# A change to a kernel

A Trainium2 kernel in raw Bass. Each change is traced through the code before it is run; then its result is given, and at the end why.

## The inputs

From the reference program:

~~~python
D_MODEL = 1024
BATCH = 1
SEQ = 256
DEPTH = 1
CHUNK = 64
PLE_DIM = 256
EPS = 1e-6
D_SGU = 1024
SGU_BLOCK = 128
SGU_HEADS = 8
SGU_HEAD_DIM = D_SGU // SGU_HEADS
D_CONV = 1024
CONV_WIDTH = 31
D_POOL = 1024
POOL_WINDOWS = (2, 4, 8, 16)
POOL_GROUPS = len(POOL_WINDOWS)
POOL_GROUP_DIM = D_POOL // POOL_GROUPS
N_BRANCH = 3
D_IN = 2 * D_SGU + 2 * D_CONV + D_POOL + N_BRANCH * D_MODEL
SPLITS = (2 * D_SGU, 2 * D_SGU + 2 * D_CONV, 2 * D_SGU + 2 * D_CONV + D_POOL)
D_FF = -(-8 * D_MODEL // (3 * 256)) * 256
HEAD_DIM = 64
N_HEADS_DIL = 8
N_HEADS_SB = 8
D_DIL = N_HEADS_DIL * HEAD_DIM
D_SB = N_HEADS_SB * HEAD_DIM
D_MIX = D_DIL + D_SB
DILATION_PATTERNS = ((128, 1), (512, 4), (2048, 16))
SB_BLOCK = 128
N_GROUPS = 4
EXPERTS_PER_GROUP = 8
N_EXPERTS = N_GROUPS * EXPERTS_PER_GROUP
TOP_K = 2
D_FF_EXPERT = D_MODEL // 2
MOE_BLOCK = 128
NORM_EPS = 1e-6
_drawn_inputs = setup_inputs
def setup_inputs(seed=0):
    out = dict(first_inputs(seed))
    for name, value in second_inputs(seed + 1).items():
        if name != "x":
            out[name + "_2"] = value
    return out
def setup_inputs(seed=0):
    import zlib
    import numpy as np
    out = dict(_drawn_inputs(seed))
    spreads = {}
    factors = {'g_sgu_v': 3.193,
     'b_sgu_v': 8.0,
     'b_dw': 3.369,
     'b_conv_ln': 6.66,
     'b_ada_2': 3.798,
     'g_mix_2': 8.0,
     'g_dil_out_2': 8.0,
     'g_sb_out_2': 8.0,
     'g_ffn_2': 8.0,
     'g_final_2': 2.873}
    for name, (base, spread) in spreads.items():
        noise = np.random.default_rng([zlib.crc32(name.encode()), seed]).standard_normal(out[name].shape)
        drawn = base * np.exp(spread * noise) if base else spread * noise
        out[name] = __import__('jax').numpy.asarray(drawn.astype(out[name].dtype))
    for name, factor in factors.items():
        out[name] = (out[name] * factor).astype(out[name].dtype)
    return out
~~~

## The kernel

This version passes the check below. Parts that the changes do not touch are left out, as marked.

~~~python
from contextlib import ExitStack
import numpy as np
import concourse.bass as bass
from concourse import mybir
F32 = mybir.dt.float32
F32R = mybir.dt.float32r
I32 = mybir.dt.int32
ALU = mybir.AluOpType
ACTF = mybir.ActivationFunctionType
AX = mybir.AxisListType.X
T = 256
D = 1024
NFF = 22
NE = 32
EPS = 1e-6
WIN = (2, 4, 8, 16)
NRAW = 4
# ... lines 18 to 20 left out
def constants():
    p = np.arange(128)
    at, parts, n = {}, [], 0
    def put(name, a):
        nonlocal n
        a = np.asarray(a, np.float32).reshape(128, -1)
        at[name] = (n, a.shape[1])
        parts.append(a)
        n += a.shape[1]
    put("ident", np.eye(128))
    put("eps", np.full((128, 1), EPS))
    put("one", np.ones((128, 1)))
    put("zero", np.zeros((128, 1)))
    put("iota", np.tile(np.arange(1, 33)[None], (128, 1)))
    put("ones", np.ones((128, 128)))
    put("upto", p[:, None] >= p[None, :])
    put("before", p[:, None] < p[None, :])
    put("mean", np.full((128, 128), 1.0 / D))
    put("sgum", (p[:, None] // 64) <= (p[None, :] // 64))
    put("invc", np.tile(np.stack([1.0 / np.minimum(np.arange(1, 17), w) for w in WIN]).reshape(1, -1), (128, 1)))
    dist = np.concatenate([p[:, None] - p[None, :], p[:, None] + 128 - np.arange(256)[None, :]], 1)
    count = ((dist >= 0) & (dist <= 128)) * 1.0 + ((dist >= 0) & (dist % 4 == 0)) + ((dist >= 0) & (dist % 16 == 0))
    put("dist", np.where(count > 0, dist, 1e30))
    put("count", np.concatenate([count[:, o:o + 128].T for o in (0, 128, 256)], 1))
    sb = np.concatenate([np.where(p[:, None] < p[None, :], 0.0, -BIG), np.zeros((128, 128)),
                         np.where(p[:, None] < p[None, :], 0.0, -BIG)], 1)
    put("sbneg", sb)
    return np.concatenate(parts, 1), at
class Seq:
    def __init__(self, eng):
        self.eng, self.seen, self.count, self.latest = eng, {}, {}, None
    def wait_ge(self, sem, value):
        if value > self.seen.get(id(sem), 0):
            self.eng.wait_ge(sem, value)
            self.seen[id(sem)] = value
    def up(self, sem):
        n = self.count[id(sem)] = self.count.get(id(sem), 0) + 1
        self.latest = sem, n
        return sem
    def n(self, sem):
        return self.count.get(id(sem), 0)
# ... lines 62 to 64 left out
        self.source, self.half = source, half
# ... lines 66 to 75 left out
def stream_plan():
    units, first = [], {}
    def plan(stage, name, half, r=slice(None), c=slice(None)):
        first.setdefault(stage, len(units))
        units.append(Unit(lambda I: I[name][0].reshape(-1, I[name].shape[-1])[r, c], half))
    def whole(stage, name, a):
        plan(stage, name, by_columns, c=slice(a, a + 256))
    def rows_of(stage, name, a, n):
        for j in range(n):
            for i in range(2):
                plan(stage, name, by_rows, slice(512 * i, 512 * i + 512), slice(a + 512 * j, a + 512 * j + 512))
# ... lines 87 to 102 left out
    def ada_unit():
        j, half = ADA_ORDER[len(ada) // 2], len(ada) % 2
        ada.append(len(units))
        plan("ada", "w_ada_2", None, slice(512 * half, 512 * half + 512), slice(512 * j, 512 * j + 512))
    for n in range(4):
        conv_at.append(len(units))
# ... lines 109 to 114 left out
    for n in range(NFF // 2):
        ff_at.append(len(units))
# ... lines 117 to 120 left out
    for c in range(11):
        if c in (2, 4):
            ada_unit()
        wide_at.append(len(units))
        plan("wide", "w_ffn_out", by_rows, r=slice(256 * c, 256 * c + 256))
# ... lines 126 to 132 left out
        whole("w_out_2", "w_out_2", 256 * n)
    n_split = 0
    for v, u in enumerate(units):
        u.slot = (v - len(units)) % NRAW
        u.landed = 16 * (v // NRAW + 1)
        u.n = None
        if u.half:
            u.n, n_split = n_split, n_split + 1
    for a in range(len(units)):
        if units[a].half:
            before = [u for u in units[:a] if u.half and u.n == units[a].n - NSP]
            units[a].same = bool(before) and before[0].half is units[a].half
    return units, first, ada, ff_at, wide_at, conv_at
COLUMNS = (("g_mix_pre", 8), ("b_dw", 8), ("g_conv_ln", 8), ("b_conv_ln", 8), ("s_pool", 8), ("g_ffn_pre", 8),
           ("c_2", 8), ("g_mix_2", 8), ("g_ffn_2", 8), ("g_dil_out_2", 4), ("g_sb_out_2", 4), ("g_sgu_v", 8), ("b_sgu_v", 8),
           ("w_dw", 248), ("b_ada_2", 40))
N_COL = sum(n for _, n in COLUMNS)
EXPERT_WEIGHTS = []
for _x in range(NE + 1):
    if _x < NE:
# ... lines 153 to 158 stand in the diff
            return ctx.enter_context(nc.semaphore(name))
        ps = [ctx.enter_context(nc.psum_tensor(f"ps{i}", [128, 512], F32)) for i in range(8)]
        base = (nc.sbuf_base + 31) // 32 * 32
        def at(name, off, n, dt=F32, parts=128):
            assert base + 4 * (off + n) <= nc.sbuf_usable_end, (name, off, n)
            return nc.alloc_sbuf_tensor_at(name, [parts, n], dt, offset=base + 4 * off)[:, :]
        O_X, O_RAW, O_SPL, O_XA, O_XB, O_AR = 3456, 5504, 13696, 25984, 30080, 34176
        TOP = 57048
        e0 = const_at["iota"][0] + const_at["iota"][1]
        cst_w = max(o + n for o, n in const_at.values())
        CST = at("cst", 0, 2056)
        def c_(name):
            o, n = const_at[name]
            return CST[:, o:o + n]
        ident, ones, mean, iota = c_("ident"), c_("ones"), c_("mean"), c_("iota")
        before, upto = c_("before"), c_("upto")
        X = at("X", O_X, 2048).rearrange("p (t n) -> p t n", t=2)
        COL = at("COL", 2056, N_COL)
        SM = at("SM", 2440, 600)
        RAW = [at(f"raw{i}", O_RAW + 2048 * i, 2048) for i in range(NRAW)]
        SPH = [at(f"sph{i}", O_SPL + 4096 * i, 2048, F32R) for i in range(NSP)]
        SPLO = [at(f"spl{i}", O_SPL + 4096 * i + 2048, 2048, F32R) for i in range(NSP)]
        XA = tuple(k8(at(n, O_XA + 2048 * i, 2048, F32R)) for i, n in enumerate(("xah", "xal")))
        XB = tuple(k8(at(n, O_XB + 2048 * i, 2048, F32R)) for i, n in enumerate(("xbh", "xbl")))
# ... lines 183 to 188 left out
        def ar(off, n, k=None):
            ar_n[0] += 1
            v = at(f"ar{ar_n[0]}", O_AR + off, n)
            return v if k is None else v.rearrange("p (k n) -> p k n", k=k)
        units, first, ada_at, ff_at, wide_at, conv_at = stream_plan()
        G = ar(0, 6144, 24)
        CV = ar(6144, 8 * 286, 8)
        CVO = ar(8432, 2048, 8)
        U = ar(10480, 2048, 8)
        V = ar(12528, 2048, 2)
        ZP = ar(12528, 8 * 272, 8)
        ZC = ar(14704, 8 * 272, 8)
        TMP = ar(16880, 1024)
        ZB = ar(6144, 8 * 272, 8)
        WS, WST = ar(0, 1024), ar(1024, 1024)
        BSR, TAB = ar(2048, 1024), ar(3072, 1024)
        SQ = ar(10480, 2048, 8)
        ADA = ar(0, 6144)
# ... lines 207 to 209 left out
        GR = ar(10480, 1024)
        FF = [at(f"ff{p}", O_AR + 6144 + 5632 * p, NFF * 256, F32R).rearrange("p (k n) -> p k n", k=NFF)
              for p in range(2)]
        PR = ar(14704, 512, 2)
        PT = tuple(at(f"pt{p}", O_AR + 17904 + 512 * p, 512, F32R).rearrange("p (k n) -> p k n", k=2)
                   for p in range(2))
        PLE = at("ple", O_XA, 2048).rearrange("p (t n) -> p t n", t=2)
        GR2 = at("gr2", O_XA + 2048, 1024)
        TMPF = at("tmpf", O_XA + 3072, 1024)
# ... lines 219 to 221 left out
        QK = {kind: ar(6144 + 1024 * n, 1024, 4) for n, kind in enumerate(("qd", "kd", "qs", "ks"))}
        VV = {kind: at(kind, O_X + 1024 * n, 1024).rearrange("p (k n) -> p k n", k=2) for n, kind in enumerate(("vd", "vs"))}
        TMPA = at("tmpa", O_XA + 3072, 1024)
        LA = [ar(2048 + 1536 * n, 1536, 4) for n in range(2)]
        LB = [ar(10240 + 1536 * n, 1536, 4) for n in range(2)]
        LT = [ar(8192 - 2048 * n, 1536, 4) for n in range(2)]
        DG = ar(13312, 256)
        HF = ar(6144, 2048, 8)
        RD = [at(f"rd{n}", O_XA + 512 * n, 512) for n in range(2)]
        OSQ = {kind: at(f"osq_{kind}", O_XA + 2048 + 1024 * n, 1024) for n, kind in enumerate("ds")}
        ORS = {kind: c_(of)[:, 0:256] for kind, of in (("d", "sbneg"), ("s", "count"))}
        XAO = {kind: tuple(x[:, 4 * n:4 * n + 4, :] for x in XA) for n, kind in enumerate("ds")}
        XTO = ar(0, 2048, 8)
        XTN = k8(at("xtn", O_X, 2048))
        CW = at("cw", O_XA + 1024, 288).rearrange("p (k n) -> p k n", k=8)
        CWS = at("cws", O_XA + 1312, 36)
        SQA, SQ2 = ar(2048, 256), [ar(2304 + 256 * n, 256) for n in range(2)]
        HN = ar(1024, 2048, 2)
        w_out_units = [units[first["w_out_2"] + n] for n in range(4)]
        RING = [at(f"ring{n}", TOP - 4096 - 4096 * n, 4096) for n in range(2)]
        RING += [at("ring2", O_RAW, 4096), at("ring3", O_XB, 4096), at("ring4", O_RAW + 4096, 4096)]
# ... lines 243 to 258 stand in the diff
                      for i, n in enumerate(("AS", "RK", "WL")))
        FLAG = at("FLAG", 3384, 1, I32)
        SW = [ar(256 * n, 256) for n in range(2)]
        SE = [ar(512 + 256 * n, 256) for n in range(2)]
        SWT = [ar(6144 + 256 * n, 256) for n in range(2)]
        HS = [ar(6656 + 256 * n, 256) for n in range(2)]
        HE = [ar(10240 + 128 * n, 128) for n in range(2)]
        YP = [ar(8192 + 1024 * n, 1024) for n in range(2)]
        o_xg = (const_at["dist"][0] + 7) // 8 * 8
        XG = [k8(at("xg0", o_xg, 1024)), k8(ar(7168, 1024))]
        GFI = at("gfi", o_xg, 1024)
        JUNK, OUT = RING[4][:, 0:512], RING[5][:, 0:2048].rearrange("p (t n) -> p t n", t=2)
        row_at, NR = {}, 0
        for name, n in COLUMNS:
            row_at[name] = NR, n
            NR += n
        def col(name, k):
            a = row_at[name][0] + k
            return COL[:, a:a + 1]
        def tap(k, c):
            a = row_at["w_dw"][0] + k * 8 + c
            return COL[:, a:a + 1]
        blank, warmed = small(1), small(1)
        ss1, ss2, ss3 = small(2), small(2), small(2)
        ss6, sse3 = small(4), small(2)
        st, mv, nb = small(24), small(4), small(2)
        mu, rs = (mv.rearrange("p (t n) -> p t n", t=2)[:, :, i] for i in range(2))
        ss4 = [small(4), small(4)]
        ssp, sse = [small(2), small(2)], [small(2), small(2)]
        cond = small(8)
        MC = small(40)
        mx = small(16)
        mx3 = mx.rearrange("p (t h) -> p t h", t=2)
        rsx, CB = small(2), small(36)
        gm, gs = small(2), small(2)
        EX, G1 = small(10).rearrange("p (t g) -> p t g", t=2), small(8).rearrange("p (t g) -> p t g", t=2)
        TG = small(8).rearrange("p (t g) -> p t g", t=2)
        hot1, hot2, tmp32 = (small(64).rearrange("p (t g) -> p t g", t=2) for _ in range(3))
        w1, w2 = small(2), small(2)
        TMX = small(76).rearrange("p (t n) -> p t n", t=2)
        M8 = small(16).rearrange("p (t n) -> p t n", t=2)
        ixs = [small(2)]
        over, left = small(1), small(1)
        so4, so, soe = small(4), small(2), small(2)
        raw_sem = [sem(f"d_raw{i}") for i in range(NRAW)]
        slot_sem = [sem(f"d_slot{i}") for i in range(NS - NRAW)] + raw_sem
        d_x0, d_x1, d_idn, d_cst, d_col = (sem(n) for n in ("d_x0", "d_x1", "d_idn", "d_cst", "d_col"))
        d_ws, d_gmp, d_ada, d_gfp, d_p, d_wr, d_gfi, d_out = (sem(n) for n in (
            "d_ws", "d_gmp", "d_ada", "d_gfp", "d_p", "d_wr", "d_gfi", "d_out"))
        slot_sem += [d_gfp, d_wr]
        hi_ok, lo_ok, half_used = sem("hi_ok"), sem("lo_ok"), sem("half_used")
        parts = (("norm1", 8), ("mix", 4), ("pool", 8), ("conv", 4), ("merge", 4), ("p", 1), ("norm2", 8), ("x2", 4),
                 ("norm3", 4), ("heads_d", 2), ("heads_s", 2))
        part_at = {name: sum(n for _, n in parts[:i]) for i, (name, _) in enumerate(parts)}
        act_hi, act_lo = sem("act_hi"), sem("act_lo")
        x_ok = sem("x_ok")
        X1, X2, X3, X4 = 0, 8, 16, 24
        (n_mm, tile0_mm, wsum_mm, mix_mm, mean_mm, pool_mm, wide_mm, xt_mm, mc_mm, mr_mm, sb_mm,
         sbs_mm, sv_mm, di_mm, dt_mm, dv_mm, os_mm, xo_mm, cb_mm, ss_mm, rt_mm, hn_mm, rk_mm, ov_mm, xg_mm, gu_mm,
         turn_mm, down_mm, y0_mm, y_mm) = (
            sem(n) for n in (
            "n_mm tile0_mm wsum_mm mix_mm mean_mm pool_mm wide_mm xt_mm mc_mm mr_mm sb_mm sbs_mm sv_mm "
            "di_mm dt_mm dv_mm os_mm xo_mm cb_mm ss_mm rt_mm hn_mm rk_mm ov_mm xg_mm gu_mm turn_mm down_mm y0_mm y_mm "
            ).split())
        (warm_ok, nsq_ok, dg_ok, v_ok, sig_ok, vs_ok, u_ok, z_ok, g_ok, sq_ok, crs_ok, silu_ok, vnorm_ok, ple_ok, post_ok,
         cond_ok, ffa_ok, pg_ok, hfa_ok, qkv_ok, mr_ok, sbe_ok, die_ok, osq_ok, hs_ok,
         rs_ok, hn_ok, ex_ok, xga_ok, hsa_ok, fin_ok) = (
            sem(n) for n in (
            "warm_ok nsq_ok dg_ok v_ok sig_ok vs_ok u_ok z_ok g_ok sq_ok crs_ok silu_ok vnorm_ok ple_ok post_ok cond_ok "
# ... lines 328 to 330 left out
        (blank_ok, rv_ok, vst_ok, vn_ok, glu_ok, tap_ok, cs_ok, wst_ok, tab_ok, mix_ok, pools_ok, cc_ok, cn_ok,
         bra_ok, brc_ok, brb_ok, az_ok, ada_ok, ffm_ok, mc_ok, pg2_ok, hf_ok, sbm_ok, sbw_ok, dim_ok, lt_ok,
         od_ok, ors_ok, xo_ok, cw_ok, sqa_ok, rsv_ok, route_ok, rk_ok, wl_ok, se_ok, sw_ok, xgv_ok, hsm_ok, he_ok,
         swt_ok, ypv_ok, so_ok) = (
            sem(n) for n in (
            "blank_ok rv_ok vst_ok vn_ok glu_ok tap_ok cs_ok wst_ok tab_ok mix_ok pools_ok cc_ok cn_ok bra_ok "
            "brc_ok brb_ok az_ok ada_ok ffm_ok mc_ok pg2_ok hf_ok sbm_ok sbw_ok dim_ok lt_ok od_ok ors_ok xo_ok "
            "cw_ok sqa_ok rsv_ok route_ok rk_ok wl_ok se_ok sw_ok xgv_ok hsm_ok he_ok swt_ok ypv_ok so_ok "
            ).split())
        zero_ok = sem("zero_ok")
        bank_of, taken = {}, {}
        tile0 = {b: i + 1 for i, b in enumerate((s, j) for s, m in (("v", 2), ("w_out", 2), ("ple_gate", 2), ("vd", 1),
                                                                      ("vs", 1)) for j in range(m))}
        qkv_at = {"qs0": 1, "ks0": 2, "qs1": 3, "ks1": 4, "qd0": 5, "kd0": 6, "qd1": 7, "kd1": 8, "vd": 10, "vs": 12}
        ada_used = [4 * m + 4 + 2 * min(m // 2, 10) for m in range(len(ada_at))]
        N_ADA = ada_used[-1]
        PARTS = (0, 2, 1, 3)
        def x3(q):
            return X3 + 2 * PARTS.index(q) + 2
        def lead(n):
            return max(1, 2 * n)
        def behind(n):
            return min(2 * n + 3, NFF)
        def head(kind, h):
# ... lines 355 to 362 stand in the diff
            w = Seq(e)
            free = [[] for _ in range(8)]
            turn_at, held = [0], set()
            def bank(name):
                i = turn_at[0]
                while i in held:
                    i = (i + 1) % 8
                turn_at[0] = (i + 1) % 8
                bank_of[name] = i
                return i
            def claim(b):
                for s, n in free[b]:
                    w.wait_ge(s, n)
            def norm_tile(bb, n, tt, dg):
                w.wait_ge(dg_ok, 2 * n + tt + 1)
                for k in range(8):
                    o = (k % 2) * 256 + tt * 128
                    claim(bb[k // 2])
                    mm = e.matmul(ps[bb[k // 2]][:, o:o + 128], X[:, tt, k * 128:k * 128 + 128],
                                  dg[:, 128 * tt:128 * tt + 128], start=True, stop=True)
# ... lines 383 to 390 left out
            def fm_unit(v, name, xT, ready):
# ... lines 392 to 395 left out
                for h in range(2):
                    c = slice(h * 128, h * 128 + 128)
# ... lines 398 to 405 left out
            def tm_part(stage, n, outs, xT, ready, tiles, done):
                u, i = units[first[stage] + n], n % 2
                H, L = k4(SPH[u.n % NSP]), k4(SPLO[u.n % NSP])
                for h in range(2):
                    w.wait_ge(lo_ok, 2 * u.n + h + 1)
                    for tt in tiles:
                        c = slice(tt * 128, tt * 128 + 128)
# ... lines 413 to 440 left out
            def wide(v, bb, xT, start, stop, tiles=(0, 1)):
                u = units[v]
                H, L = k2(SPH[u.n % NSP]), k2(SPLO[u.n % NSP])
                for k in range(2):
                    w.wait_ge(lo_ok, 2 * u.n + k + 1)
                    for j in range(2 * tiles[0], 2 * tiles[-1] + 2):
                        cc, cn = slice((j // 2) * 128, (j // 2) * 128 + 128), slice((j % 2) * 512, (j % 2) * 512 + 512)
# ... lines 448 to 506 left out
            for n in range(12):
# ... lines 508 to 515 left out
                elif n == 10:
# ... lines 517 to 523 left out
            WP = RAW[u.slot].rearrange("p (g k n) -> p g k n", g=4, k=2)
            w.wait_ge(raw_sem[u.slot], u.landed)
# ... lines 526 to 539 left out
            taken["ada0"] = list(free[ab])
# ... lines 541 to 567 left out
            taken["ada"] = list(free[ab])
# ... lines 569 to 655 left out
            for n in range(4):
                turn_at[0] = gb[n]
                nb3.append(bank(("norm3", n)))
# ... lines 659 to 756 left out
            def out_part(n, ks, start, stop):
                u = units[first["w_out_2"] + n]
                H, L = k8(SPH[u.n % NSP]), k8(SPLO[u.n % NSP])
                for h in range(2):
# ... lines 761 to 765 left out
                    c = slice(h * 128, h * 128 + 128)
# ... lines 767 to 841 left out
            for tt in range(2):
                c = slice(tt * 128, tt * 128 + 128)
# ... lines 844 to 882 left out
                n = g % 2
                w.wait_ge(se_ok, 2 * g + 2)
                for i, k0 in enumerate((0, 4)):
                    b = bank(("xg", g, i))
                    claim(b)
                    w.wait_ge(hn_ok, 2 * i + 2)
                    for k in range(k0, k0 + 4):
                        for tt in range(2):
                            mm = e.matmul(ps[b][:, (k - k0) * 128:(k - k0) * 128 + 128],
                                          HN[:, tt, k * 128:k * 128 + 128], SE[n][:, tt * 128:tt * 128 + 128],
                                          start=(tt == 0), stop=(tt == 1))
                    mm.then_inc(w.up(xg_mm), 1)
                    free[b] = [(xga_ok if i else xgv_ok, 4 * g + 4)]
            def gate_up(x, quarters):
                g = x // 4
                if 0 in quarters:
                    b = bank(("gu", x))
                    claim(b)
                    held.add(b)
                b = bank_of["gu", x]
# ... lines 903 to 909 stand in the diff
                                      W[:, q // 2, k % 2, (q % 2) * 256:(q % 2) * 256 + 256], start=(k == 0),
                                      stop=(k == 7))
                    if k % 2:
                        mm.then_inc(w.up(gu_mm), 1)
                if 3 in quarters:
                    held.discard(b)
                    free[b] = [(hsm_ok, x + 1)]
            def turn(x):
                n, b = (x // 4) % 2, bank(("turn", x))
                claim(b)
                w.wait_ge(hsm_ok, x + 1)
                for j in range(2):
                    mm = e.transpose(ps[b][:, 64 * j:64 * j + 64], HS[x % 2][0:64, 128 * j:128 * j + 128],
                                     ident[0:64, 0:64])
                w.wait_ge(sw_ok, 2 * (x // 4) + 2)
                for tt in range(2):
                    o = tt * 128 + (x % 4) * 32
                    for q in range(4):
                        mm = e.matmul(ps[b][32 * q:32 * q + 32, 128 + 128 * tt:256 + 128 * tt], SW[n][:, o:o + 32], ident,
                                      start=True, stop=True)
                mm.then_inc(w.up(turn_mm), 1)
                free[b] = [(swt_ok, x + 1)]
            def down(x):
                bb = [bank(("dn", x, nn)) for nn in range(2)]
                w.wait_ge(he_ok, x + 1)
                for nn in range(2):
# ... lines 936 to 942 stand in the diff
                    mm.then_inc(w.up(down_mm), 1)
                    free[bb[nn]] = [(ypv_ok, 2 * x + nn + 1)]
            def scatter(x):
                w.wait_ge(swt_ok, x + 1)
                for nn in range(2):
                    w.wait_ge(ypv_ok, 2 * x + nn + 1)
                    for tt in range(2):
                        mm = e.matmul(ps[yb[tt * 2 + nn]][:, :], SWT[x % 2][:, tt * 128:tt * 128 + 128],
                                      YP[x % 2][:, nn * 512:nn * 512 + 512], start=False, stop=(x == NE - 1))
                        if x == NE - 1 or (nn and tt):
                            mm.then_inc(w.up(y_mm), 1)
            gather(0)
            for x in range(NE + 2):
                if x == 3:
                    b = bank("ov")
                    claim(b)
                    w.wait_ge(wl_ok, 2)
                    e.matmul(ps[b][:, 0:1], ones, over, start=True, stop=True).then_inc(w.up(ov_mm), 1)
                    free[b] = [(wl_ok, 3)]
                if x < NE:
# ... lines 963 to 965 left out
                if x == NE:
# ... lines 967 to 969 left out
                if x < NE:
                    gate_up(x, (2, 3))
                if 1 <= x < NE:
                    turn(x - 1)
                if 1 <= x <= NE:
                    down(x - 1)
                if x % 4 == 1 and x + 3 < NE:
                    gather(x // 4 + 1)
        split_order = [u for u in units if u.half]
        def next_split(v):
            return min(len(split_order), sum(u.half is not None for u in units[:v + 1]) + NSP - 1)
        def scalar(e):
# ... lines 982 to 987 left out
            def split_one():
                u = split_order[begun[0]]
                begun[0] += 1
                w.wait_ge(raw_sem[u.slot], u.landed)
                for h in range(2):
                    if u.n >= NSP:
                        w.wait_ge(half_used, 2 * (u.n - NSP) + (h + 1 if u.same else 2))
                    e.activation(u.half(SPH[u.n % NSP], h), u.half(RAW[u.slot], h), ACTF.Copy).then_inc(w.up(hi_ok), 1)
# ... lines 996 to 1015 left out
            e.dma_start(CST[:, 0:e0], I["cst"][:, 0:e0]).then_inc(d_idn, 16)
            e.dma_start(COL, I["col"]).then_inc(d_col, 16)
# ... lines 1018 to 1032 left out
            e.dma_start(WS, I["ws"]).then_inc(d_ws, 16)
            e.dma_start(BSR, I["b_sgu_s"].rearrange("a h i -> a (h i)")[0].partition_broadcast(128)).then_inc(d_ws, 16)
# ... lines 1035 to 1062 left out
            for n in range(4):
# ... lines 1064 to 1073 left out
                elif n > 1:
# ... lines 1075 to 1113 left out
            e.dma_start(PR.rearrange("p k n -> p (k n)"), I["pt"]).then_inc(d_p, 16)
# ... lines 1115 to 1131 left out
            e.dma_start(GR, I["g_mix_post"][0].partition_broadcast(128)).then_inc(d_gmp, 16)
# ... lines 1133 to 1169 left out
            e.dma_start(ADA[0:1, 5120:6144], I["b_ada_2"][:, 5120:6144]).then_inc(d_ada, 16)
# ... lines 1171 to 1182 left out
            for n in range(NFF // 2):
# ... lines 1184 to 1192 left out
                if n == 1:
                    own()
                    e.dma_start(GR2, I["g_ffn_post"][0].partition_broadcast(128)).then_inc(d_gfp, 16)
# ... lines 1196 to 1243 left out
            e.dma_start(WR.rearrange("p k n -> p (k n)"), I["wr"]).then_inc(d_wr, 16)
# ... lines 1245 to 1361 left out
            def gather(g):
                w.wait_ge(xg_mm, 2 * g + 2)
                if g >= 2:
                    w.wait_ge(gu_mm, 16 * (g - 1))
# ... lines 1366 to 1370 left out
            for x in range(NE + 2):
                if x < NE:
                    w.wait_ge(gu_mm, 4 * x + 4)
                    if x >= 2:
                        w.wait_ge(turn_mm, x - 1)
                    e.activation(HS[x % 2][0:64, :], ps[bank_of["gu", x]][0:64, 0:256], ACTF.Silu)\
                        .then_inc(w.up(hsa_ok), 1)
                if x % 4 == 1 and x + 3 < NE:
                    gather(x // 4 + 1)
                if x == 28:
                    w.wait_ge(gu_mm, 4 * x)
                    e.dma_start(GFI, I["g_final_2"].partition_broadcast(128)).then_inc(d_gfi, 16)
            warm(ACTF.Sqrt)
            def last_square(tt, nn):
                w.wait_ge(y_mm, NE + 2 * nn + tt)
                own()
                e.activation(JUNK, ps[bank_of["y", 2 * tt + nn]][:, :], ACTF.Square,
                             accum_out=so4[:, 2 * tt + nn:2 * tt + nn + 1]).then_inc(w.up(fin_ok), 1)
# ... lines 1389 to 1393 left out
            for tt, nn in ((0, 0), (1, 0), (0, 1)):
                last_square(tt, nn)
# ... lines 1396 to 1402 left out
        def vector(e):
# ... lines 1404 to 1425 left out
            def low_of(part, i, src, dst):
                k = slice(2 * i, 2 * i + 2)
# ... lines 1428 to 1431 left out
            def low_bank(part, i, b, dst):
                k = slice(2 * i, 2 * i + 2)
# ... lines 1434 to 1474 left out
            for tt in range(2):
                for nn in range(2):
                    own()
                    e.bn_stats(st[:, (tt * 2 + nn) * 6:(tt * 2 + nn) * 6 + 6],
                               V[:, tt, nn * 512:nn * 512 + 512]).then_inc(w.up(vst_ok), 1)
# ... lines 1480 to 1538 left out
            for g, (S_, width) in enumerate(zip((ZB, ZC, ZB, ZC), WIN)):
                k = slice(2 * g, 2 * g + 2)
# ... lines 1541 to 1580 left out
            def ada(m):
                u, j, name = units[ada_at[m]], ADA_ORDER[m // 2], "ada" if m > 1 else "ada0"
                w.wait_ge(raw_sem[u.slot], u.landed)
# ... lines 1584 to 1587 left out
                for i in range(4):
                    k, v = 4 * (m % 2) + i, k4(RAW[u.slot])[:, i, :]
                    own()
                    if k == 0 and j < 10:
                        e.tensor_scalar(acc, v, cond[:, 0:1], None, ALU.mult).then_inc(w.up(ada_ok), 1)
                        continue
# ... lines 1594 to 1614 left out
            def post_gain(p, stage, grow, j, X0):
                tt, c, f = j // 2, slice((j % 2) * 512, (j % 2) * 512 + 512), ps[bank_of[stage, j]][:, :]
# ... lines 1617 to 1623 left out
            def post_add(p, stage, tt, X0):
# ... lines 1625 to 1627 left out
                for nn in range(2):
                    c, f = slice(nn * 512, nn * 512 + 512), ps[bank_of[stage, 2 * tt + nn]][:, :]
# ... lines 1630 to 1668 left out
            def x2_low(tt):
                for half in range(2):
                    c = slice(128 * tt, 128 * tt + 128)
# ... lines 1672 to 1690 left out
            def gated_embedding(q):
                tt, c, v = q // 2, slice((q % 2) * 512, (q % 2) * 512 + 512), ps[bank_of["ple_gate", q]][:, :]
                w.wait_ge(pg_ok, PARTS.index(q) + 1)
# ... lines 1694 to 1697 left out
            def old(tt):
# ... lines 1699 to 1715 left out
            old(0)
# ... lines 1717 to 1725 left out
            old(1)
# ... lines 1727 to 1895 left out
            def gather(g):
                n = g % 2
                io = iota.unsqueeze(1).broadcast_to((128, 4, 32))
                if g >= 2:
                    w.wait_ge(gu_mm, 16 * (g - 1))
# ... lines 1901 to 1921 left out
            for x in range(NE + 2):
# ... lines 1923 to 1935 left out
                if x < NE:
# ... lines 1937 to 1939 left out
                    e.tensor_tensor(h[0:64, :], h[0:64, :], ps[bank_of["gu", x]][64:128, 0:256], ALU.mult)\
                        .then_inc(w.up(hsm_ok), 1)
                if 1 <= x <= NE:
                    y = x - 1
                    w.wait_ge(turn_mm, y + 1)
                    if y >= 2:
                        w.wait_ge(down_mm, 2 * y - 2)
# ... lines 1947 to 1953 left out
                    for nn in range(2):
                        c = slice(nn * 512, nn * 512 + 512)
                        w.wait_ge(down_mm, 2 * y + nn + 1)
                        own()
                        e.tensor_tensor(YP[y % 2][:, c], ps[bank_of["dn", y, nn]][:, :], GATE[:, c], ALU.mult)\
                            .then_inc(w.up(ypv_ok), 1)
                if x % 4 == 1 and x + 3 < NE:
                    gather(x // 4 + 1)
            w.wait_ge(d_gfi, 16)
            def last_gain(tt, nn, squares):
                c = slice(nn * 512, nn * 512 + 512)
                w.wait_ge(fin_ok, squares)
                if nn == 0:
# ... lines 1967 to 1970 left out
                e.tensor_tensor(OUT[:, tt, c], ps[bank_of["y", 2 * tt + nn]][:, :], GFI[:, c], ALU.mult)\
# ... lines 1972 to 1985 left out
            last_scale(1)
        def gpsimd(e):
            w = Seq(e)
            begun = [0]
            def split_one():
                u = split_order[begun[0]]
                begun[0] += 1
                for h in range(2):
                    w.wait_ge(hi_ok, 2 * u.n + h + 1)
                    e.tensor_tensor(u.half(SPLO[u.n % NSP], h), u.half(RAW[u.slot], h), u.half(SPH[u.n % NSP], h),
                                    ALU.subtract).then_inc(w.up(lo_ok), 1)
            split_one()
            e.memset(CV[:, :, 0:30], 0.0).then_inc(w.up(zero_ok), 1)
            while begun[0] < len(split_order):
                split_one()
        def sync(e):
            w = Seq(e)
            def load(a, b):
                for v in range(a, b):
                    u = units[v]
# ... lines 2006 to 2013 stand in the diff
                            w.wait_ge(lo_ok, 2 * old.n + 2)
                        elif v - NRAW in ada_at:
                            w.wait_ge(ada_ok, ada_used[ada_at.index(v - NRAW)])
                        else:
                            w.wait_ge(pool_mm, 4)
                    e.dma_start(RAW[u.slot], I["stream"][v]).then_inc(raw_sem[u.slot], 16)
            e.dma_start(X[:, 0, :], I["x"][0, 0:128, :]).then_inc(d_x0, 16)
            e.dma_start(X[:, 1, :], I["x"][0, 128:256, :]).then_inc(d_x1, 16)
            load(0, NRAW)
            e.dma_start(CST[:, e0:cst_w], I["cst"][:, e0:cst_w]).then_inc(d_cst, 16)
            load(NRAW, len(units))
            def raws_free(*raws):
# ... lines 2026 to 2036 stand in the diff
                elif n == 6:
                    w.wait_ge(dv_mm, 2)
                elif n == 8:
                    raws_free(0, 1)
                elif n == 10:
                    w.wait_ge(half_used, 2 * units[first["vs"] + 1].n + 2)
                elif n == 12:
                    w.wait_ge(sv_mm, 2)
                elif n == 13:
                    raws_free(2)
                elif n == 14:
                    raws_free(3)
                elif 15 <= n < 23:
# ... lines 2050 to 2062 stand in the diff
                    w.wait_ge(*((fin_ok, 7 + tt) if nn else (so_ok, 7 + 3 * tt)))
                    e.dma_start(out[0, 128 * tt:128 * tt + 128, c], OUT[:, tt, c]).then_inc(d_out, 16)
        with nc.Block() as block:
            block.tensor(tensor)
            block.scalar(scalar)
            block.vector(vector)
            block.gpsimd(gpsimd)
            block.sync(sync)
        general(nc, I, out, nc.values_load(FLAG[0:1, 0:1], min_val=0, max_val=1), d_out, HN, (MC[:, 32:40], MC[:, 24:32]),
                [bank_of["y", j] for j in range(4)], GATE, GFI, c_("eps"), ident, WL, RING, ps, (YP[1], k4(YP[0])))
        with nc.Block() as block:
            @block.sync
            def _(e):
                e.wait_ge(d_out, 64)
def general(nc, I, out, flag, d_out, HN, modulation, yb, gate, GFI, eps, ident, WL, ring, ps, room):
    TMP, HH = room
    HT, XS = k8(ring[4][:, 0:2048]), ring[4][:, 2048:4096].rearrange("p (t n) -> p t n", t=2)
    OUT, Y = (ring[i][:, 0:2048].rearrange("p (t n) -> p t n", t=2) for i in (5, 6))
    so, JUNK = ring[7][:, 0:2], ring[7][:, 1024:2048]
    half = [r[:, 2048 * i:2048 * i + 2048] for r in ring[0:3] for i in range(2)]
# ... lines 2083 to 2085 left out
    with ExitStack() as ctx:
# ... lines 2087 to 2089 left out
        with nc.If(flag > 0):
# ... lines 2091 to 2095 left out
                    eng.wait_ge(d_out, 64)
                @block.tensor
                def _(eng):
                    eng.wait_ge(s_x, 4)
                    for k in range(8):
                        for tt in range(2):
                            o = (k % 2) * 256 + tt * 128
                            mm = eng.transpose(ps[k // 2][:, o:o + 128], HN[:, tt, k * 128:k * 128 + 128], ident)
                    mm.then_inc(s_t, 1)
                @block.vector
                def _(eng):
                    for j in range(4):
                        eng.tensor_copy(XS[:, j // 2, (j % 2) * 512:(j % 2) * 512 + 512], ps[yb[j]][:, :]).then_inc(s_x, 1)
                    eng.wait_ge(s_t, 1)
                    for k in range(8):
                        eng.tensor_scalar(HT[:, k, :], ps[k // 2][:, (k % 2) * 256:(k % 2) * 256 + 256], gain[:, k:k + 1],
                                          shift[:, k:k + 1], ALU.mult, ALU.add)
            nc.all_engine_barrier()
            with nc.Fori(0, NE) as x:
                with nc.Block() as block:
# ... lines 2116 to 2124 stand in the diff
                        eng.wait_ge(s_0, 32)
                        eng.wait_ge(s_1, 32)
                        for f in range(4):
                            for n in range(2):
                                for k in range(8):
                                    mm = eng.matmul(ps[f][:, n * 256:n * 256 + 256],
                                                    S[k // 2][:, n, k % 2, f * 128:f * 128 + 128], HT[:, k, :],
                                                    start=(k == 0), stop=(k == 7))
                            mm.then_inc(s_pe, 1)
                        eng.wait_ge(s_d, 32)
                        eng.wait_ge(s_dve, 4)
                        for j in range(4):
                            for k in range(4):
                                mm = eng.matmul(ps[4 + j][:, :], HH[:, k, (j // 2) * 128:(j // 2) * 128 + 128],
                                                W[j % 2][:, k, :], start=(k == 0), stop=(k == 3))
                            mm.then_inc(s_pe, 1)
                    @block.scalar
                    def _(eng):
                        for f in range(4):
                            eng.wait_ge(s_pe, f + 1)
                            eng.activation(TMP[:, f * 256:f * 256 + 256], ps[f][:, 0:256], ACTF.Silu).then_inc(s_act, 1)
                    @block.vector
                    def _(eng):
# ... lines 2148 to 2151 left out
                        for j in range(4):
                            y = Y[:, j // 2, (j % 2) * 512:(j % 2) * 512 + 512]
                            eng.wait_ge(s_pe, 5 + j)
                            eng.scalar_tensor_tensor(out=y, in0=ps[4 + j][:, :], scalar=WL[:, j // 2, bass.ds(x, 1)],
# ... lines 2156 to 2173 left out
                @block.scalar
                def _(eng):
                    for tt in range(2):
                        eng.wait_ge(s_v, 3 + tt)
                        if tt:
                            eng.wait_ge(s_n, 2)
                        eng.activation(JUNK, XS[:, tt, :], ACTF.Square, accum_out=so[:, tt:tt + 1]).then_inc(s_n, 1)
                        eng.wait_ge(s_n, 2 * tt + 1)
                        eng.activation(so[:, tt:tt + 1], so[:, tt:tt + 1], ACTF.Sqrt, bias=eps, scale=1.0 / D)\
                            .then_inc(s_n, 1)
                @block.sync
                def _(eng):
                    for tt in range(2):
                        eng.wait_ge(s_v, 2 * tt + 6)
                        eng.dma_start(out[0, 128 * tt:128 * tt + 128, :], OUT[:, tt, :]).then_inc(d_out, 16)
                    eng.wait_ge(d_out, 96)
def by_128(a):
    return a.reshape(-1, 128, a.shape[1]).transpose(1, 0, 2).reshape(128, -1)
def laid_out(inputs):
    I = {name: np.asarray(a) for name, a in inputs.items()}
# ... lines 2194 to 2203 stand in the diff
    out["wr"] = by_128(np.concatenate([I["w_group_2"][0], I["w_expert_2"][0]], 1))
    return out
def kernel(**inputs):
    import concourse.bacc as _bacc
    from concourse.bass_utils import run_bass_kernel_spmd as _run
    nc = _bacc.Bacc("TRN2", target_bir_lowering=False, num_devices=1, dynamic_dma_scratch_size=1024)
    arrays, I = {}, {}
    for name, a in laid_out(inputs).items():
        arrays[f"in_{name}"] = a = np.ascontiguousarray(a)
        I[name] = nc.dram_tensor(f"in_{name}", a.shape, mybir.dt.from_np(a.dtype), kind="ExternalInput").ap()
    cst, at = constants()
    arrays["in_cst"] = cst
    I["cst"] = nc.dram_tensor("in_cst", cst.shape, F32, kind="ExternalInput").ap()
    out = nc.dram_tensor("out_0", (1, T, D), F32, kind="ExternalOutput").ap()
    program(nc, I, out, at)
    r = _run(nc, [arrays], core_ids=[0])
    return r.results[0]["out_0"]
~~~

## The check

Each version is built for the chip and then run in the instruction-level simulator with its race detector on. The run must end, and the outputs must be finite and agree with the reference within bounds. A version can fail by a data race, a semaphore race, a deadlock, NaN or inf, wrong values, a read of memory that it has not written, or a refusal by the build. The simulator fills memory that was never written with NaN and refuses most reads of bytes that still belong to an earlier tile. The race detector takes semaphore waits and drains, with what follows from them, as order. Queue order serves between TensorE's matmuls and transposes, except in the row-tile case below; on another engine it does not order a compute instruction's write after an earlier compute instruction's read, whatever the distance. It also counts as data races, when nothing orders them, two engines on one PSUM bank and 32-partition quadrant, reads included; two matmuls from different row tiles of one tiling mode into one bank and quadrant; and two Pool instructions in which different Q7 cores both read or both write the same 16 partitions, the cores being counted from each operand's start partition. A wait on an engine's compute instruction covers its earlier compute instructions. Most reads of SBUF or PSUM bytes last written under another tensor's name are refused, padding included.

## Change 1, to the kernel above

~~~diff
--- before.py
+++ after.py
@@ -153,6 +153,12 @@
         EXPERT_WEIGHTS += [("gu", _x, q) for q in range(4)]
     if _x:
         EXPERT_WEIGHTS += [("dn", _x - 1, nn) for nn in range(2)]
+def expert_whole(I, s):
+    kind, x, j = EXPERT_WEIGHTS[s]
+    return I["gu"][x, j // 2] if kind == "gu" else I["dn"][x]
+def expert_half(I, s):
+    j = EXPERT_WEIGHTS[s][2] % 2
+    return expert_whole(I, s)[:, 2048 * j:2048 * j + 2048]
 def program(nc, I, out, const_at):
     with ExitStack() as ctx:
         def sem(name):
@@ -243,16 +249,17 @@
         for n in (1, 2, 3):
             RING.append(at(f"ring{n + 4}", O_SPL + 4096 * (w_out_units[n].n % NSP), 4096))
         RING += [at("ring8", O_XA, 4096), at("ring9", O_AR + 10496, 4096)]
-        SLOT = [r[:, 2048 * i:2048 * i + 2048] for n in (0, 1, 9, 2, 3) for r in (RING[n],) for i in range(2)]
-        SLOT.append(ar(3072, 2048))
-        SLOT += [r[:, 2048 * i:2048 * i + 2048] for r in RING[4:9] for i in range(2)]
-        SLOT.append(at("slotx", O_X, 2048))
+        WHOLE = [RING[n] for n in (0, 1, 9, 2, 3, 4, 5, 6, 7, 8)]
+        SLOT = [r[:, 2048 * i:2048 * i + 2048] for r in WHOLE for i in range(2)]
+        SLOT += [ar(3072, 2048), at("slotx", O_X, 2048)]
         NS = len(SLOT)
         SLOT += [ar(6144, 2048), ar(8192, 2048)]
-        FIRST = [0, 1, 2, NS, 3, 4, 5, NS + 1] + list(range(6, NS))
+        FIRST = [0, 1, 2, NS, 3, 4, 5, NS + 1, 6, 7, 8, 9, NS - 2] + list(range(10, NS - 2)) + [NS - 1]
         ISSUED = [0, 1, 2, 4, 5, 6, 3] + list(range(7, len(EXPERT_WEIGHTS)))
         def place(s):
             return FIRST[s] if s < NS + 2 else (s - NS - 2) % NS
+        def paired(s):
+            return 34 <= s < 184 and place(s) < NS - 2
         RT = at("RT", 3040, 84).rearrange("p (t n) -> p t n", t=2)
         WC = at("WC", 3128, 64).rearrange("p (t n) -> p t n", t=2)
         AS, RK, WL = (at(n, 3192 + 64 * i, 64).rearrange("p (t n) -> p t n", t=2)
@@ -355,8 +362,12 @@
             return QK[kind][64 * (h % 2):64 * (h % 2) + 64, h // 2, :]
         slot_landed, per_slot = {}, [0] * (NS - NRAW) + [16 * sum(u.slot == i for u in units) for i in range(NRAW)] + [16, 16]
         for s, entry in enumerate(EXPERT_WEIGHTS):
-            per_slot[place(s)] += 16
-            slot_landed[entry] = per_slot[place(s)]
+            i = place(s)
+            if paired(s) and i % 2:
+                slot_landed[entry] = slot_sem[i - 1], per_slot[i - 1]
+            else:
+                per_slot[i] += 16
+                slot_landed[entry] = slot_sem[i], per_slot[i]
         def slot_of(entry):
             return place(EXPERT_WEIGHTS.index(entry))
         def tensor(e):
@@ -903,7 +914,7 @@
                 for k in range(2 * quarters[0], 2 * quarters[-1] + 2):
                     w.wait_ge(xgv_ok if k < 4 else xga_ok, 4 * g + k % 4 + 1)
                     i = slot_of(("gu", x, k // 2))
-                    w.wait_ge(slot_sem[i], slot_landed[("gu", x, k // 2)])
+                    w.wait_ge(*slot_landed["gu", x, k // 2])
                     W = SLOT[i].rearrange("p (w k n) -> p w k n", w=2, k=2)
                     for q in range(4):
                         mm = e.matmul(ps[b][32 * q:32 * q + 32, 0:256], XG[g % 2][:, k, (x % 4) * 32:(x % 4) * 32 + 32],
@@ -936,7 +947,7 @@
                     i = slot_of(("dn", x, nn))
                     W = k4(SLOT[i])
                     claim(bb[nn])
-                    w.wait_ge(slot_sem[i], slot_landed[("dn", x, nn)])
+                    w.wait_ge(*slot_landed["dn", x, nn])
                     for j in range(4):
                         mm = e.matmul(ps[bb[nn]][32 * j:32 * j + 32, :], HE[x % 2][:, 32 * j:32 * j + 32],
                                       W[:, 2 * (j % 2) + j // 2, :], start=True, stop=True)
@@ -2006,8 +2017,7 @@
                     if v == first["qs1"]:
                         w.wait_ge(half_used, 2 * units[wide_at[10]].n + 2)
                         for t in ISSUED[0:4]:
-                            e.dma_start(SLOT[place(t)], I["gu"][EXPERT_WEIGHTS[t][1], EXPERT_WEIGHTS[t][2]])\
-                                .then_inc(slot_sem[place(t)], 16)
+                            e.dma_start(SLOT[place(t)], expert_half(I, t)).then_inc(slot_sem[place(t)], 16)
                     if v >= NRAW:
                         old = units[v - NRAW]
                         if old.half:
@@ -2026,11 +2036,20 @@
                 for v in range(len(units) - NRAW, len(units)):
                     if units[v].slot in raws:
                         w.wait_ge(lo_ok, 2 * units[v].n + 2)
+            def consumed(s):
+                old = [t for t in range(s) if place(t) == place(s)]
+                if old:
+                    kind, x, j = EXPERT_WEIGHTS[old[-1]]
+                    w.wait_ge(*((gu_mm, 4 * x + j + 1) if kind == "gu" else (down_mm, 2 * x + j + 1)))
             for n, s in enumerate(ISSUED):
-                kind, x, j = EXPERT_WEIGHTS[s]
                 i = place(s)
-                old = [t for t in range(s) if place(t) == i]
                 if n < 4:
+                    continue
+                if paired(s):
+                    if i % 2 == 0:
+                        consumed(s)
+                        consumed(s + 1)
+                        e.dma_start(WHOLE[i // 2], expert_whole(I, s)).then_inc(slot_sem[i], 16)
                     continue
                 if n == 4:
                     w.wait_ge(dt_mm, 8)
@@ -2050,13 +2069,9 @@
                     w.wait_ge(half_used, 2 * w_out_units[min((n - 13) // 2, 3)].n + 2)
                 elif n == 23:
                     w.wait_ge(y0_mm, 1)
-                elif old:
-                    kind0, x0, j0 = EXPERT_WEIGHTS[old[-1]]
-                    if kind0 == "gu":
-                        w.wait_ge(gu_mm, 4 * x0 + j0 + 1)
-                    else:
-                        w.wait_ge(down_mm, 2 * x0 + j0 + 1)
-                e.dma_start(SLOT[i], I[kind][x, j]).then_inc(slot_sem[i], 16)
+                else:
+                    consumed(s)
+                e.dma_start(SLOT[i], expert_half(I, s)).then_inc(slot_sem[i], 16)
             for tt in range(2):
                 for nn in range(2):
                     c = slice(nn * 512, nn * 512 + 512)
@@ -2116,9 +2131,12 @@
                     @block.sync
                     def _(eng):
                         for j, s in enumerate((s_0, s_0, s_1, s_1)):
-                            eng.dma_start(half[j], I["gu"][bass.ds(x, 1), j].rearrange("a p n -> p (a n)")).then_inc(s, 16)
+                            c = slice(2048 * (j % 2), 2048 * (j % 2) + 2048)
+                            eng.dma_start(half[j], I["gu"][bass.ds(x, 1), j // 2, :, c].rearrange("a p n -> p (a n)"))\
+                                .then_inc(s, 16)
                         for j in range(2):
-                            eng.dma_start(half[4 + j], I["dn"][bass.ds(x, 1), j].rearrange("a p n -> p (a n)"))\
+                            c = slice(2048 * j, 2048 * j + 2048)
+                            eng.dma_start(half[4 + j], I["dn"][bass.ds(x, 1), :, c].rearrange("a p n -> p (a n)"))\
                                 .then_inc(s_d, 16)
                     @block.tensor
                     def _(eng):
@@ -2194,10 +2212,10 @@
     out = {name: np.ascontiguousarray(I[name]) for name in
            ("x", "b_sgu_s", "g_mix_post", "g_ffn_post", "b_ada_2", "g_final_2")}
     out["stream"] = np.stack([by_128(u.source(I)) for u in stream_plan()[0]])
-    gu = np.stack([I[n][0].reshape(NE, 4, 2, 128, 512) for n in ("w_gate_2", "w_up_2")], 2)
-    out["gu"] = np.ascontiguousarray(gu.transpose(0, 1, 4, 2, 3, 5)).reshape(NE, 4, 128, 2048)
-    out["dn"] = np.ascontiguousarray(I["w_down_2"][0].reshape(NE, 4, 128, 2, 512).transpose(0, 3, 2, 1, 4))\
-        .reshape(NE, 2, 128, 2048)
+    gu = np.stack([I[n][0].reshape(NE, 2, 2, 2, 128, 512) for n in ("w_gate_2", "w_up_2")], 3)
+    out["gu"] = np.ascontiguousarray(gu.transpose(0, 1, 5, 2, 3, 4, 6)).reshape(NE, 2, 128, 4096)
+    out["dn"] = np.ascontiguousarray(I["w_down_2"][0].reshape(NE, 4, 128, 2, 512).transpose(0, 2, 3, 1, 4))\
+        .reshape(NE, 128, 4096)
     out["col"] = np.concatenate([I[n].reshape(-1, 128)[:k].T for n, k in COLUMNS], 1)
     out["pt"] = by_128(I["p"][0, 0].T)
     out["ws"] = np.ascontiguousarray(I["w_sgu_s"][0].transpose(2, 0, 1)).reshape(128, 1024)
~~~

### Trace

1. The hunks, in order.
 - `expert_whole`/`expert_half` are new DRAM views.
 - `WHOLE`, `SLOT`, `FIRST` and `paired` renumber the weight slots.
 - `slot_landed` becomes a (semaphore, value) pair, and odd slots of pairs use the even slot's semaphore.
 - `gate_up` and `down` wait on that pair.
 - `load` issues four early halves through `expert_half`.
 - `consumed(s)` and the paired branch appear in sync's issue loop, and its final `elif old` becomes `else`.
 - `general` slices the new arrays.
 - `laid_out` packs `gu` as [32,2,128,4096] and `dn` as [32,128,4096].

2. Layout. New `gu` has axes expert, j//2, j%2, w, k, p, n, and `transpose(0, 1, 5, 2, 3, 4, 6)` gives p, j%2, w, k, n. Columns 2048*(j%2) onward hold w, k, n, as `"p (w k n)"` reads them. For `dn`, `transpose(0, 2, 3, 1, 4)` gives p, nn, k, n, so half nn is k, n, as `k4` expects. In `general`, the slice leaves [1,128,2048] and the size-one axis merges as before. The data agree.

3. Entry numbers. gu x q sits at s = 6x-2+q for x >= 1 and dn x-1 at 6x+2, 6x+3; there are 192 entries. `NS` is 20+2 = 22. For s >= 24 `place` is (s-24)%22, so its parity is that of s. Even s is q=0, q=2 or nn=0, so a pair is always one `expert_whole`. The bounds are 34 (place 10) and 184 (place 6), both even, so no pair is cut.

4. First trip through the slots. Before, s=12 went to slot 10 = `ar(3072, 2048)`, and s=13..22 to slots 11..20 = rings 4..8. Now s=12 goes to `NS - 2` = 20, which is the same bytes, and s=13..22 go to 10..19, again the same bytes. s=23 stays in slot 21. Memory is unchanged here, but slot numbers also choose semaphores; step 8 follows that.

5. Do pairs overwrite a live half? s=34 writes ring4 whole after `consumed(34)` (old s=13, gu2 q3: gu_mm 12) and `consumed(35)` (old s=14, dn1 nn0: down_mm 3). A middle one, s=100 (place 10), waits for 78 and 79. The last pair, s=182 (place 4), waits for 160 and 161. Both halves are awaited. s=184 is single: it writes only slot 6 after s=162 was read, and that read followed the whole pair landing. `consumed` on both halves closes it.

6. Counts and deadlock. A paired odd entry takes `per_slot[i - 1]`, just raised by its even partner; singles raise their own semaphore and the DMA does the same. s=185 uses slot 7's semaphore, which received nothing since the last single there, and its count agrees. Sync waits for entries 21 or 22 places back, all read by TensorE before the new one is needed: s=34 serves gu6 and needs only down(1). No cycle results.

7. The tail. s=188, 189 (dn30) land in ring4 and s=190, 191 (dn31) in ring5. `JUNK` is ring4 and `OUT` is ring5's first half. `last_square` waits `y_mm, NE + 2 * nn + tt`, which follows the last scatter and hence down(31). `OUT` is written after `fin_ok`. Whole DMAs and readers all use the ring tensor's own name. Nothing fails there.

8. Semaphores of the moved slots. `slot_sem = [... range(NS - NRAW)] + raw_sem` gives slots 18..21 the semaphores raw_sem[0..3]. Before, s=12 incremented d_slot10, and raw semaphores were first reused at n=20 and later. Now s=12 increments raw_sem[2], issued at n=12 behind only `w.wait_ge(sv_mm, 2)` and earlier waits. Can a stream wait on raw_sem[2] still be pending?

9. With `u.slot = (v - len(units)) % NRAW`, the last four units are w_out_2 0..3 in raw slots 0..3. Raw slot 2 belongs to w_out_2 number 2 (w2). Its split on ScalarE does `w.wait_ge(raw_sem[u.slot], u.landed)`. Sync's last waits before the DMA of n=12 are `raws_free(0, 1)`, covering w0 and w1, then `half_used` of vs unit 1, then `sv_mm` 2. The wait proving w2 split, `raws_free(2)`, comes at n=13, one trip after the increment. The load of w2 was issued earlier on the same queue, but DMA completion is not FIFO per issuing engine. The Trainium skill's DMA page warns that two DMAs in flight sharing one semaphore can satisfy the first one's wait before its data has landed.

10. Does `sv_mm` 2 imply that the scalar wait has passed? NSP is (25984-13696)/4096 = 3, so splitting w2 needs `half_used` of vs unit 1. `next_split` at vs unit 1 reaches only w1; w2 becomes due at the step of w_out_2 unit 0. The sv matmuls need the vs values, available as soon as vs unit 1 is done, and the score tiles: `LA` has room for all eight heads, and the qs and ks units come first, so those exponentials can be long past. ScalarE can therefore split w2 beside sv, with nothing printed ordering it ahead. The scalar order between vs and w_out_2 is left out, so an early split ahead of a vs copy could still close the hole.

11. The remaining reuses are later: raw_sem[0] at n=21, raw_sem[1] at n=22, raw_sem[3] at n=23, all after `raws_free`. TensorE's wait for s=12 asks for the full total, so it is sound by itself. Only the scalar wait for w2 is exposed.

12. Weighing. Layout, pairing, ring reuse and progress all close. The one open place is raw_sem[2], incremented at n=12 before `raws_free(2)`, while ScalarE's `u.landed` wait for w2 has no printed order against it. The values would probably stay right in time, but the race detector would report a wait that two DMAs can meet. The forecast is a semaphore race, with real doubt because the deciding scalar lines are not printed.

Verdict before the run: it fails with a semaphore race (chance of passing: 44 in 100).

### Result

The version failed with a semaphore race.

~~~text
SemaphoreRace: SP (I-11201) increments semaphore 102:d_raw2 from 512 to 528 and is not ordered after Activation (I-8108)'s wait for it >= 512, which can be met by SP (I-11184) (incremented it to 512) and also by this update: on hardware the wait may pass after either.
~~~

## Trying a fix

Steps 8 and 9 found it: I-11201 is entry 12's DMA raising d_raw2 to 528 at `n == 12`, I-8108 the split's wait for 512, I-11184 the last stream load. The repair must put `raws_free(2)` before that DMA; other raw semaphores are already so guarded.

~~~diff
--- before.py
+++ after.py
@@ -2062,4 +2062,5 @@
                 elif n == 12:
                     w.wait_ge(sv_mm, 2)
+                    raws_free(2)
                 elif n == 13:
                     raws_free(2)
~~~

`raws_free(2)` waits on `lo_ok`, which follows Pool's wait on `hi_ok` and so ScalarE's wait for 512. The update to 528 then comes after that wait and after every increment it counted. Sync already made the same wait one trip later, and the split needs nothing from entry 12, so a new deadlock is unlikely. Counts and addresses stay. What remains is a second fault that the first report hid. Chance of passing: 90 in 100.

The patched version passed the check.

The run confirms that `raws_free(2)` ahead of s=12's DMA closes the race and hides no second fault in the check; the patched version was not run on a chip. The patch cures the fault and gives up this DMA's overlap with the split of w_out_2 unit 2. "The repair must put `raws_free(2)` before that DMA" is too strong: a semaphore other than `d_raw2` for slot 20 would also do. I-11184, called "the last stream load", is the load of w_out_2 unit 2, the last one on `d_raw2`; the last of the whole stream is that of unit 3, on `d_raw3`.

## Why change 1 failed

An increment that a wait did not count is safe when it is ordered after that wait, or after the increments that the wait counted. A slot's number chooses its semaphore, so the renumbering moved s=12's increment to `d_raw2`, where it had neither order.

In the passing kernel `d_raw2` was first reused by s=22, after `raws_free(2)`.

A chip could be harmed (not run): the DMA page says that early engine completions of a second in-flight DMA on one semaphore can pass the first one's wait before its data has landed.

The trace in hindsight. The forecast was right. Steps 8 and 9 decided it, by the true cause. Step 6 is false in "entries 21 or 22 places back": s=24 to 26 look back 24, s=27 to 29 look back 23, and s=44 looks back 32 to s=12; the absence of a cycle does not suffer. Step 3's formula for dn x-1 is false at x = 32, where no gu entries come first: dn31 sits at 190 and 191, as step 7 has it, and the pairing argument does not suffer. Step 10 rested on left-out scalar lines and a guess about `LA` and the sv matmuls. The result settles that doubt: nothing orders s=12's increment after ScalarE's wait, and the patched version passes once something does.

To carry over. When a change renumbers slots whose semaphores are chosen by index, recompute which semaphore each moved entry raises, and check that its first increment is ordered after every older wait on that semaphore, or after the increments which that wait counted, even where the bytes stay the same.
